# A change to a kernel

A Trainium2 kernel in raw Bass. Each change is traced through the code before it is run; then its result is given, and at the end why.

## The inputs

From the reference program:

~~~python
D_MODEL = 1024
BATCH = 1
SEQ = 256
DEPTH = 2
HY_WIDTH = 768
HY_EMB = 33
HY_FFN = 64
HY_FAST_DECAY_PCT = 0.3
HY_SLOW_DECAY_PCT = 1.5
HY_TARGET = 1e-2
HEAD_DIM = 64
ATT_GROUPS = ((128, 1), (512, 4), (2048, 16))
HEADS_PER_GROUP = 4
N_HEADS = HEADS_PER_GROUP * len(ATT_GROUPS)
ATT_WIDTH = N_HEADS * HEAD_DIM
ATT_OUT = HEADS_PER_GROUP * HEAD_DIM
ROPE_THETA = 10000.0
N_BRANCHES = 2
IN_SPLITS = (3 * HY_WIDTH, ATT_WIDTH, ATT_WIDTH, ATT_WIDTH, D_MODEL, D_MODEL)
IN_COLS = sum(IN_SPLITS)
N_EXPERTS = 16
N_GROUPS = 4
EXPERTS_PER_GROUP = N_EXPERTS // N_GROUPS
TOP_K = 2
D_EXPERT = 512
NORM_EPS = 1e-6
MASK_VALUE = -1e30
kernel_name = "hybrid_hyena_dilated_attn_grouped_moe_encoder"
_drawn_inputs = setup_inputs
def setup_inputs(seed: int = 0) -> dict:
    key = jax.random.key(seed)
    ks = iter(jax.random.split(key, 32))
    def nrm(shape, scale):
        return jax.random.normal(next(ks), shape, jnp.float32) * scale
    D, E, F = D_MODEL, N_EXPERTS, D_EXPERT
    C3 = 3 * HY_WIDTH
    return {
        "x": nrm((BATCH, SEQ, D), 1.0),
        "c": nrm((BATCH, D), 1.0),
        "norm1_g": 1.0 + nrm((DEPTH, D), 0.02),
        "norm2_g": 1.0 + nrm((DEPTH, D), 0.02),
        "w_ada": nrm((DEPTH, D, 6 * D), D ** -0.5),
        "b_ada": nrm((DEPTH, 6 * D), 0.02),
        "w_in": nrm((DEPTH, D, IN_COLS), D ** -0.5),
        "w_sc": nrm((DEPTH, 3, C3), 3 ** -0.5),
        "b_sc": nrm((DEPTH, C3), 0.02),
        "hf_w1": nrm((DEPTH, HY_EMB, HY_FFN), HY_EMB ** -0.5),
        "hf_b1": nrm((DEPTH, HY_FFN), 0.1),
        "hf_w2": nrm((DEPTH, HY_FFN, HY_FFN), HY_FFN ** -0.5),
        "hf_b2": nrm((DEPTH, HY_FFN), 0.1),
        "hf_w3": nrm((DEPTH, HY_FFN, HY_FFN), HY_FFN ** -0.5),
        "hf_b3": nrm((DEPTH, HY_FFN), 0.1),
        "hf_w4": nrm((DEPTH, HY_FFN, 2 * HY_WIDTH), 0.01),
        "hf_freq": 1.0 + nrm((DEPTH, HY_FFN), 0.01),
        "hy_bias": nrm((DEPTH, HY_WIDTH), 0.5),
        "w_br_h": nrm((DEPTH, HY_WIDTH, D), HY_WIDTH ** -0.5),
        "w_br_a": nrm((DEPTH, ATT_OUT, D), ATT_OUT ** -0.5),
        "w_out": nrm((DEPTH, D, D), D ** -0.5),
        "router_w": nrm((D, E), D ** -0.5),
        "router_bias": nrm((E,), 0.01),
        "moe_w1": nrm((DEPTH, E, D, F), D ** -0.5),
        "moe_w3": nrm((DEPTH, E, D, F), D ** -0.5),
        "moe_w2": nrm((DEPTH, E, F, D), F ** -0.5),
        "final_g": 1.0 + nrm((D,), 0.02),
    }
def setup_inputs(seed=0):
    import zlib
    import numpy as np
    out = dict(_drawn_inputs(seed))
    spreads = {}
    factors = {'hf_freq': 8.0, 'final_g': 2.796}
    for name, (base, spread) in spreads.items():
        noise = np.random.default_rng([zlib.crc32(name.encode()), seed]).standard_normal(out[name].shape)
        drawn = base * np.exp(spread * noise) if base else spread * noise
        out[name] = __import__('jax').numpy.asarray(drawn.astype(out[name].dtype))
    for name, factor in factors.items():
        out[name] = (out[name] * factor).astype(out[name].dtype)
    return out
~~~

## The kernel

This version passes the check below. Parts that the changes do not touch are left out, as marked.

~~~python
from collections import deque
from contextlib import ExitStack
import numpy as np
import concourse.bass as bass
from concourse import mybir
F32 = mybir.dt.float32
I32 = mybir.dt.int32
ALU = mybir.AluOpType
ACT = mybir.ActivationFunctionType
AX = mybir.AxisListType
P = 128
D = 1024
SEQ = 256
DEPTH = 2
NT = SEQ // P
ND = D // P
HY = 768
NH_CH = HY // P
NSC = 3 * NH_CH
EMB = 33
FFN = 64
HD = 64
HALF = HD // 2
GROUPS = 3
# ... lines 25 to 28 left out
DILATION = (1, 4, 16)
CLASSES = DILATION[1]
CLASS = SEQ // CLASSES
# ... lines 32 to 38 left out
NF = FE // P
# ... lines 40 to 49 left out
MOE = [(s, m, e) for s in range(STEPS) for m in range(3) for e in range(max(TILES[s]) + 1)]
# ... lines 51 to 71 stand in the diff
C_IOTA = C_TRI + P
# ... lines 73 to 82 left out
C_ALL = C_FOLD + NE
R_N1 = 0
R_WSC = R_N1 + ND
R_BSC = R_WSC + 3 * NSC
R_HYB = R_BSC + NSC
# ... lines 88 to 94 left out
TWOPI_LO = float(2.0 * np.pi - 6.28125)
PI_SAFE = 3.1415925
def constants():
    f64 = np.float64
# ... lines 99 to 116 stand in the diff
    tab[:, C_COS:C_COS + SEQ] = np.tile(np.cos(ang), (P // HALF, 1))
    tab[:, C_SIN:C_SIN + SEQ] = -np.tile(np.sin(ang), (P // HALF, 1))
    tab[:, C_SIN + SEQ:C_SIN + 2 * SEQ] = np.tile(np.sin(ang), (P // HALF, 1))
    row, j = np.arange(P) % CLASS, np.arange(CLASS)
    for t in range(NT):
# ... lines 122 to 124 left out
        near = (row[:, None] - j[None, :]) % (DILATION[2] // CLASSES) == 0
# ... lines 126 to 141 left out
    tab[:, C_UP:C_UP + EPG * EPG] = np.triu(np.ones((EPG, EPG)), 1).reshape(1, -1)
    tab[:, C_TWO:C_TWO + EPG] = TOP_K - 0.5 - np.arange(EPG)
    tab[:, C_ONCE:C_ONCE + EPG] = 0.5 - np.arange(EPG)
# ... lines 145 to 157 stand in the diff
            return ctx.enter_context(nc.sbuf_tensor(name, shape, dt))
        def sem(name):
            return ctx.enter_context(nc.semaphore(name))
        ring = [sb(f"ring{r}", [P, 8 * W]) for r in range(RING)]
        cst = sb("cst", [P, C_ALL])
        x = sb("x", [P, NT, D])
        xn = sb("xn", [P, NT, D])
        hT = sb("hT", [P, ND, SEQ])
        g2b = sb("g2b", [P, D])
        wide = sb("wide", [P, 5 * HY + 2 * NH_CH * SEQ + D + 2 * SEQ])
# ... lines 168 to 173 stand in the diff
        KX = hy[:, 4 * HY:5 * HY]
        x0T = hy[:, 5 * HY:5 * HY + NH_CH * SEQ].rearrange("p (c n) -> p c n", c=NH_CH)
        zvT = hy[:, 5 * HY + NH_CH * SEQ:5 * HY + 2 * NH_CH * SEQ].rearrange("p (c n) -> p c n", c=NH_CH)
        spare = hy[:, 5 * HY:5 * HY + 4 * W]
# ... lines 178 to 180 left out
        vrows = [sb(f"vrow{L}", [R_ALL, P]) for L in range(DEPTH)]
        brow = sb("brow", [DEPTH * 6 * ND, P])
        vTs = [sb(f"vT{L}", [P, R_ALL]) for L in range(DEPTH)]
        bT = sb("bT", [P, DEPTH, 6 * ND])
# ... lines 185 to 191 stand in the diff
        hw1 = sb("hw1", [EMB, DEPTH, FFN])
        hw2 = sb("hw2", [DEPTH * FFN, FFN])
        hw3 = sb("hw3", [DEPTH * FFN, FFN])
# ... lines 195 to 209 left out
        cut = [0]
        def region(size):
            a = area[:, cut[0]:cut[0] + size]
            cut[0] += size
            assert cut[0] <= AREA, cut[0]
# ... lines 215 to 223 stand in the diff
        acc_start = [region(W) for _ in range(2)]
        acc_main = [yatT[:, :, :].rearrange("p c n -> p (c n)"), acc_start[1]]
        cut[0] = 0
        qr = region(GROUPS * 2 * SEQ).rearrange("p (g x n) -> p g x n", g=GROUPS, x=2)
        kr = region(GROUPS * 2 * SEQ).rearrange("p (g x n) -> p g x n", g=GROUPS, x=2)
        v0 = region(NT * GW).rearrange("p (t n) -> p t n", t=NT)
# ... lines 230 to 235 stand in the diff
        ztok = xn[:, :, :].rearrange("p t d -> p (t d)")[:, 0:NT * HY].rearrange("p (t c) -> p t c", t=NT)
        sg = xn[:, :, :].rearrange("p t d -> p (t d)").rearrange("p (b t n) -> p b t n", b=2, t=NT)
        cut[0] = 0
# ... lines 239 to 241 left out
        cut[0] = 0
# ... lines 243 to 270 left out
        part = turned_in[:, ND * 32:].rearrange("p (t s) -> p t s", t=NT)
        better = [region(NT * NG * EPG * EPG).rearrange("p (a e f) -> p a e f", a=NT * NG, e=EPG) for _ in range(3)]
        ahead_g = [region(NT * NG * NG).rearrange("p (t g h) -> p t g h", t=NT, g=NG) for _ in range(3)]
        gscore, grank, chosen = [region(NT * NG).rearrange("p (t g) -> p t g", t=NT) for _ in range(3)]
        xT = hT[:, :, :].rearrange("p k n -> p (k n)").rearrange("p (t k s) -> p t k s", t=NT, k=ND)
        def row(i, tt):
# ... lines 277 to 283 stand in the diff
                return taps0[rows, b * HY + n * HW2:b * HY + (n + 1) * HW2]
            if b == 0:
                return g1b[rows, n * HW2:(n + 1) * HW2]
# ... lines 287 to 296 stand in the diff
        ones = cst[:, C_ONE:C_ONE + P]
        iota = cst[:, C_IOTA:C_IOTA + P]
        desc = cst[:, C_DESC:C_DESC + NE]
# ... lines 300 to 315 left out
        s_rest = sem("s_rest")
# ... lines 317 to 323 stand in the diff
        v_chain = sem("v_chain")
# ... lines 325 to 340 left out
        v_kt = sem("v_kt")
        p_ks = sem("p_ks")
        a_ks = sem("a_ks")
        v_kx = sem("v_kx")
# ... lines 345 to 347 left out
        v_hT = sem("v_hT")
# ... lines 349 to 354 stand in the diff
        a_v = sem("a_v")
# ... lines 356 to 450 left out
        def slot(L, kind, b, half=0):
# ... lines 452 to 454 left out
        for L, kind, b in blocks:
# ... lines 456 to 459 left out
        def released(L, kind, b, half):
# ... lines 461 to 477 left out
            if half == 0:
                return p_half, (L * STEPS + s) * 3 + m + 1
            return (p_up, (L * STEPS + s) * 2 + 1 + m) if m < 2 else (p_down, (L * STEPS + s + 1) * 2)
        def acc(L, n):
            return acc_main[n % 2] if n >= N_EARLY else (acc_next if L else acc_start)[n % 2]
        def spectra_after(L, c):
# ... lines 484 to 490 stand in the diff
            return range(4 * spot, 4 * spot + 4) if L + 1 < DEPTH and s == SPECTRA_STEP else ()
        def nyquist_in(L, s):
            return L + 1 < DEPTH and s == SPECTRA_STEP + 1
        def filter_bank(L, n):
            return bank[(5, 4 if L else 7)[n]]
# ... lines 496 to 500 left out
        def _(sp):
            sp.dma_start(zpos[0:EMB, :], t["zpos"]).then_inc(s_mlp, 16)
            sp.dma_start(hw1[:, :, :], t["hf_w1"].rearrange("l k n -> k l n")).then_inc(s_mlp, 16)
            for n, name in ((0, "hf_b1"), (3, "hf_freq")):
                sp.dma_start(hrow[n:n + 1, :], t[name].rearrange("(a l) n -> a (l n)", a=1)).then_inc(s_mlp, 16)
            for L, kind, b, half in loads:
# ... lines 507 to 524 left out
                elif kind == "moe":
# ... lines 526 to 532 left out
                    name, order = ("moe_w1", "moe_w3", "moe_w2")[m], "(k p) f -> p k f" if m == 2 else "(p k) f -> p k f"
                    part = slice(half * (NF if m == 2 else ND) // 2, (half + 1) * (NF if m == 2 else ND) // 2)
                    sp.dma_start(dst.rearrange("p (k f) -> p k f", f=D if m == 2 else FE)[:, part, :],
                                 t[name][L, experts[e], :, :].rearrange(order, p=P)[:, part, :]).then_inc(landing, 16)
# ... lines 537 to 541 left out
        @block.gpsimd
# ... lines 543 to 550 stand in the diff
                pool.dma_start(vrow[R_N1:R_WSC, :], t["norm1_g"][L, :].rearrange("(k p) -> k p", p=P)).then_inc(s_small, 16)
                pool.dma_start(vrow[R_WSC:R_BSC, :], t["w_sc"][L, :, :].rearrange("j (k p) -> (j k) p", p=P))\
                    .then_inc(s_small, 16)
                pool.dma_start(vrow[R_BSC:R_HYB, :], t["b_sc"][L, :].rearrange("(k p) -> k p", p=P)).then_inc(s_small, 16)
                pool.dma_start(vrow[R_HYB:R_ALL, :], t["hy_bias"][L, :].rearrange("(k p) -> k p", p=P)).then_inc(s_small, 16)
# ... lines 556 to 558 left out
            for L in range(DEPTH):
                if L == 0:
                    _, landing, value = slot(0, "in", 0)
                    pool.wait_ge(landing, value)
                    pool.dma_start(cst[:, C_IC:C_ALL], t["cst"][:, C_IC:C_ALL]).then_inc(s_rest, 16)
# ... lines 564 to 571 left out
                                   .to_broadcast([P, D])).then_inc(s_gbias, 16)
# ... lines 573 to 585 stand in the diff
            pool.wait_ge(s_out, 16 * NT)
        @block.tensor
        def _(pe):
            def mm(dst, lhsT, rhs, start, stop):
                return pe.matmul(dst, lhsT, rhs, start=start, stop=stop, skip_group_check=True)
            for L in range(DEPTH):
# ... lines 592 to 597 left out
                def ada_post(n, l=L):
                    pe.wait_ge(v_ada, l * N_ADA + n + 1)
                    part = acc(l, n)
                    if n // 2 in (2, 5):
                        q = (n // 2 == 5) * 2 + n % 2
# ... lines 603 to 609 stand in the diff
                        for k in range(ND):
                            last = mm(bank[6][half, (n // 2) * ND + k:(n // 2) * ND + k + 1], part[:, k::ND],
# ... lines 612 to 627 left out
                def transposes_to_h():
                    pe.wait_ge(v_xn, L + 1)
                    for k in range(ND):
                        for tt in range(NT):
                            last = pe.transpose(bank[k // 2][:, (k % 2) * SEQ + tt * P:(k % 2) * SEQ + (tt + 1) * P],
                                                xn[:, tt, k * P:(k + 1) * P], ident)
                        if k % 2:
                            last.then_inc(p_tr, 1)
# ... lines 636 to 670 stand in the diff
                    pe.wait_ge(s_mlp23, 16 * 2)
                    for s, w in ((1, hw2), (2, hw3)):
                        pe.wait_ge(a_fh, s)
# ... lines 674 to 680 stand in the diff
                    pe.wait_ge(v_c, 2)
# ... lines 682 to 687 left out
                    pe.transpose(bank[6][:, DEPTH * P:DEPTH * P + DEPTH * 6 * ND], brow[:, :],
                                 ident[0:DEPTH * 6 * ND, 0:DEPTH * 6 * ND]).then_inc(p_vec, 1)
                    pe.wait_ge(v_vec, 4)
                    ada_post(0)
                    ada_post(1)
# ... lines 693 to 702 stand in the diff
                    transposes_to_h()
                for c in range(NSC):
                    w = block_of("in", c // 4)
                    if c >= 4:
                        pe.wait_ge(v_u, L * NSC + c - 3)
                    for k in range(ND):
                        if c == 0 and k % 2 == 0:
                            pe.wait_ge(v_hT, L * 4 + k // 2 + 1)
                        last = mm(bank[c % 4][:, 0:SEQ], w[:, k, (c % 4) * P:(c % 4 + 1) * P], hT[:, k, :],
                                  k == 0, k == ND - 1)
# ... lines 713 to 720 stand in the diff
                    col = NSC * P + g * GW
# ... lines 722 to 725 left out
                    for xx in range(2):
                        for k in range(ND):
                            for hh in range(HPG):
                                a = o + hh * HD + xx * HALF
                                last = mm(bank[4 + g % 2][hh * HALF:(hh + 1) * HALF, xx * SEQ:(xx + 1) * SEQ],
                                          w[:, k, a:a + HALF], hT[:, k, :], k == 0, k == ND - 1)
# ... lines 732 to 744 stand in the diff
                    if u == 0:
                        pe.wait_ge(a_zt, (L + 1) * 4)
# ... lines 747 to 767 stand in the diff
# ... lines 768 to 787 left out
                pe.wait_ge(v_y, (L + 1) * NH_CH)
                mm(bank[1][:, 0:NE], ones, shift_sum, True, True).then_inc(p_sh, 1)
# ... lines 790 to 805 left out
                def scores(tt):
                    if tt:
                        pe.wait_ge(v_s, L * NT + tt)
                    for xx in range(2):
                        for hh in range(HPG):
                            rows = slice(hh * HALF, (hh + 1) * HALF)
                            mm(bank[hh][:, 0:SEQ], qr[rows, 0, xx, tt * P:(tt + 1) * P], kr[rows, 0, xx, :],
                               xx == 0, xx == 1)
                    for c in range(2):
                        part = slice((2 * tt + c) * CLASS, (2 * tt + c + 1) * CLASS)
                        for g in (1, 2):
                            for xx in range(2):
                                for hh in range(HPG):
                                    rows = slice(hh * HALF, (hh + 1) * HALF)
# ... lines 820 to 830 left out
                def values(u):
                    tt, hh = u // HPG, u % HPG
                    pe.wait_ge(a_pt, L * UNITS + u + 1)
                    rows, cols = slice(hh % 2 * HD, hh % 2 * HD + HD), slice(hh * HD, (hh + 1) * HD)
# ... lines 835 to 938 left out
                mm(bank[5][:, NE:2 * NE], ones, rb[oh][:, 0, :], False, True).then_inc(p_pos, 1)
                mm(bank[6][:, 0:NE], ones, rb[oh][:, 0, :], True, False)
                mm(bank[6][:, 0:NE], ones, rb[oh][:, 1, :], False, True).then_inc(p_cnt, 1)
# ... lines 942 to 995 left out
                def scatter(s):
# ... lines 997 to 999 left out
                    for tt in range(NT):
                        for h in range(2):
                            if tt == 0:
                                pe.wait_ge(v_yS, n * 2 + h + 1)
# ... lines 1004 to 1026 stand in the diff
                    if s:
# ... lines 1028 to 1042 left out
                with pe.If(over > 0):
# ... lines 1044 to 1049 left out
                    with pe.Fori(0, NE * TURNS) as i:
# ... lines 1051 to 1058 left out
                        for which in range(2):
                            for half in range(2):
                                pe.wait_ge(X["x_in"], i * 96 + 16 * (2 * which + half + 1))
# ... lines 1062 to 1071 left out
                        for half in range(2):
                            pe.wait_ge(X["x_in"], i * 96 + 16 * (5 + half))
# ... lines 1074 to 1087 left out
        def _(sc):
            sc.dma_start(cst[:, 0:C_CT], t["cst"][:, 0:C_CT]).then_inc(s_id, 16)
# ... lines 1090 to 1094 left out
            sc.dma_start(cst[:, C_CT:C_IC], t["cst"][:, C_CT:C_IC]).then_inc(s_tab, 16)
            sc.wait_ge(p_c, 1)
            sc.activation(stat[:, 0, 0:ND], bank[0][:, 0:ND], ACT.Sigmoid).then_inc(a_c, 1)
            for L in range(DEPTH):
                vT = vTs[L]
                def squares():
# ... lines 1101 to 1104 left out
                    sc.wait_ge(a_chain, L * 4 + 1)
# ... lines 1106 to 1112 stand in the diff
                if L == 0:
                    for s in range(3):
                        sc.wait_ge(v_fu, s + 1)
# ... lines 1116 to 1123 stand in the diff
                    sc.wait_ge(p_u, L * NSC + c + 1)
                    if c >= 2 * NH_CH + 1:
                        sc.wait_ge(v_u, L * NSC + c)
                    dst = x0T[:, c, :] if c < NH_CH else zvT[:, c - NH_CH, :] if c < 2 * NH_CH else tmp[:, 0:SEQ]
                    sc.activation(dst, bank[c % 4][:, 0:SEQ], ACT.Identity,
                                  bias=vT[:, R_BSC + c:R_BSC + c + 1],
                                  scale=vT[:, R_WSC + NSC + c:R_WSC + NSC + c + 1]).then_inc(a_u, 1)
                    for u in spectra_after(L, c):
                        spectrum_kept(u, L)
                for tt in range(NT):
                    for half in range(2):
                        sc.wait_ge(p_zt, L * 4 + 2 * tt + half + 1)
                        sc.activation(ztok[:, tt, half * HW2:(half + 1) * HW2],
                                      bank[tt * 2 + half][:, 0:HW2], ACT.Copy).then_inc(a_zt, 1)
# ... lines 1138 to 1188 left out
                def keep_part(tt):
                    sc.wait_ge(p_part, L * NT + tt + 1)
                    sc.activation(part[:, tt, :], bank[tt][:, 0:P], ACT.Copy).then_inc(a_part, 1)
# ... lines 1192 to 1282 left out
        def _(dv):
# ... lines 1284 to 1292 left out
            def link(ins):
                count[0] += 1
                ins.then_inc(v_chain, 1)
                dv.wait_ge(v_chain, count[0])
            for L in range(DEPTH):
                vT = vTs[L]
# ... lines 1299 to 1303 left out
                def ada_part(n, k, l=L, kind="ada"):
                    w, landing, value = slot(L, kind, n)
                    part, c = acc(l, n), cpad[:, k, 0:1]
# ... lines 1307 to 1314 left out
                    else:
                        dv.scalar_tensor_tensor(part, wk, c, part, ALU.mult, ALU.add).then_inc(v_ada, 1)
# ... lines 1317 to 1319 left out
                def ada_gate(n):
                    if n // 2 in (2, 5):
                        g = g1b if n // 2 == 2 else g2b
                        cols = slice((n % 2) * W, (n % 2 + 1) * W)
                        dv.wait_ge(s_gbias, (L + 1) * 32)
                        dv.wait_ge(p_mod, L * N_ADA + n + 1)
                        dv.tensor_tensor(g[:, cols], bank[7][:, :], g[:, cols], ALU.add).then_inc(v_mod, 1)
# ... lines 1327 to 1339 left out
                def angle(s):
# ... lines 1341 to 1347 stand in the diff
                    link(dv.scalar_tensor_tensor(fu, fk, -TWOPI_LO, fu, ALU.mult, ALU.add))
                    dv.tensor_scalar(fu, fu, PI_SAFE, -PI_SAFE, ALU.min, ALU.max).then_inc(v_fu, 1)
                def shift_and_scale(l):
                    dv.wait_ge(p_mod, l * N_ADA + N_EARLY)
                    cols = slice(0, 2 * ND)
                    link(dv.tensor_tensor(modT[:, cols], bank[0 if l else 6][:, cols], bT[:, l, cols], ALU.add))
                    dv.scalar_tensor_tensor(A1[:, :], modT[:, ND:2 * ND], 1.0, vTs[l][:, R_N1:R_N1 + ND],
# ... lines 1355 to 1385 stand in the diff
                    dv.tensor_copy(hvT[:, :], bank[4][:, 0:4]).then_inc(v_vec, 1)
# ... lines 1387 to 1403 left out
                                   bank[6][:, DEPTH * P:DEPTH * P + DEPTH * 6 * ND]).then_inc(v_vec, 1)
# ... lines 1405 to 1411 stand in the diff
                    norm(L * 2 + 1).then_inc(v_xn, 1)
                to_h()
                for c in range(NSC):
                    dv.wait_ge(a_u, L * NSC + c + 1)
# ... lines 1416 to 1422 left out
                    if c >= 2 * NH_CH:
                        link(last)
# ... lines 1425 to 1430 stand in the diff
                        ada_parts(4, 2 * (c - 2), 2 * (c - 2) + 2)
                    if c in (9, 13):
                        ada_gate(4 + (c - 9) // 4)
                def second_shift_and_scale():
                    dv.wait_ge(p_mod, L * N_ADA + 10)
                    cols = slice(3 * ND, 5 * ND)
# ... lines 1437 to 1463 left out
                def conv_product(u):
                    m, n = u // 2, u % 2
                    if u == 0:
                        dv.wait_ge(v_kx, (L + 1) * 2)
# ... lines 1468 to 1470 left out
                    cols = slice(n * HW2, (n + 1) * HW2)
# ... lines 1472 to 1475 left out
                    dv.tensor_tensor(ct[2], zr, Ks[:, m, cols], ALU.mult)
                    link(dv.tensor_tensor(ct[3], zs, kx, ALU.mult))
                    dv.tensor_tensor(Kr[:, m, cols], ct[0], ct[1], ALU.subtract)
# ... lines 1479 to 1486 stand in the diff
                    for hh in range(HPG):
# ... lines 1488 to 1494 left out
                    dv.tensor_scalar(stat[:, 2, part], stat[:, 0, part], -SCALE, None, ALU.mult).then_inc(v_s, 1)
# ... lines 1496 to 1501 left out
                dv.wait_ge(v_u, (L + 1) * NSC)
# ... lines 1503 to 1535 left out
                for q in range(4):
# ... lines 1537 to 1542 left out
                    for tt in range(NT):
                        dv.wait_ge(a_gate, L * 8 + 2 * q + tt + 1)
                        dv.wait_ge(p_br, L * 8 + 2 * q + tt + 1)
                        cols = slice((q % 2) * W, (q % 2 + 1) * W)
# ... lines 1547 to 1549 left out
                        else:
                            link(dv.tensor_tensor(mtmp, bank[2 + tt][:, :], sg[:, q % 2, tt, :], ALU.mult))
                            dv.tensor_tensor(merged[:, tt, cols], merged[:, tt, cols], mtmp, ALU.add).then_inc(v_br, 1)
                            dv.wait_ge(v_br, L * 8 + 2 * q + tt + 1)
                def add_to_x(n, tt):
                    dv.wait_ge(p_wo, L * 4 + 2 * n + tt + 1)
                    cols = slice(n * W, (n + 1) * W)
                    link(dv.tensor_tensor(mtmp, bank[2 * n + tt][:, :], g1b[:, cols], ALU.mult))
                    dv.tensor_tensor(x[:, tt, cols], x[:, tt, cols], mtmp, ALU.add).then_inc(v_wo, 1)
# ... lines 1559 to 1681 left out
                def accumulate(s):
                    n = L * STEPS + s
                    k = 0
                    for tt in range(NT):
                        for h in range(2):
                            cols = slice(h * W, (h + 1) * W)
# ... lines 1688 to 1695 left out
                for s in range(STEPS):
                    n = L * STEPS + s
                    if s < STEPS - 1:
                        select(s + 1)
# ... lines 1700 to 1706 stand in the diff
                    dv.wait_ge(p_up, n * 2 + 2)
# ... lines 1708 to 1715 left out
                    for h in range(2):
                        cols = slice(h * W, (h + 1) * W)
                        dv.wait_ge(p_down, n * 2 + h + 1)
                        dv.tensor_tensor(yS[:, cols], bank[6 + h][:, :], g2b[:, cols], ALU.mult).then_inc(v_yS, 1)
# ... lines 1720 to 1723 left out
                with dv.If(over > 0):
                    X = spill[L]
                    dv.tensor_tensor(rb[pos_], rb[pos_], both(capc), ALU.subtract).then_inc(X["x_acc"], 1)
                    dv.wait_ge(X["x_acc"], 1)
                    settle(dv)
                    with dv.Fori(0, NE) as e:
                        for b in range(TURNS):
# ... lines 1731 to 1736 left out
                            dv.tensor_scalar(colp, colp, float(b * P), None, ALU.subtract).then_inc(X["x_chain"], 1)
# ... lines 1738 to 1749 left out
                            for h in range(2):
                                cols = slice(h * W, (h + 1) * W)
# ... lines 1752 to 1754 left out
                            for tt in range(NT):
                                for h in range(2):
                                    cols = slice(h * W, (h + 1) * W)
# ... lines 1758 to 1789 left out
~~~

## The check

Each version is built for the chip and then run in the instruction-level simulator with its race detector on. The run must end, and the outputs must be finite and agree with the reference within bounds. A version can fail by a data race, a semaphore race, a deadlock, NaN or inf, wrong values, a read of memory that it has not written, or a refusal by the build. The simulator fills memory that was never written with NaN and refuses most reads of bytes that still belong to an earlier tile.

## Change 1, to the kernel above

~~~diff
--- before.py
+++ after.py
@@ -51,21 +51,24 @@
 TURNS = 2
 W = 512
 HW2 = HY // 2
+TAPS = SEQ + 1
+FOLD = P + 1
 SCALE = HD ** -0.5
 N_ADA = 6 * D // W
 IN_A = 9
 N_EARLY = 4
-FILTER_C = 0
+FILTER_C = 2
 TAPS_STEP, SPECTRA_STEP = 3, 5
 EXTRA_LAST = 3
 RING = 6
 C_ID = 0
 C_ONE = C_ID + P
 C_CT = C_ONE + P
-C_ST = C_CT + NT * SEQ
-C_IC = C_ST + NT * SEQ
-C_IS = C_IC + NT * SEQ
-C_COS = C_IS + NT * SEQ
+C_ST = C_CT + NT * P
+C_IC = C_ST + NT * P
+C_IS = C_IC + NT * FOLD
+C_NYQ = C_IS + NT * FOLD
+C_COS = C_NYQ + FOLD
 C_SIN = C_COS + SEQ
 C_MASK = C_SIN + 2 * SEQ
 C_TRI = C_MASK + NT * KEYS
@@ -99,18 +102,20 @@
     tab = np.zeros((P, C_ALL), f64)
     tab[:, C_ID:C_ID + P] = np.eye(P)
     tok = np.arange(SEQ)
-    fr = np.arange(SEQ)
-    cos = np.cos(2 * np.pi * ((tok[:, None] * fr[None, :]) % (2 * SEQ)) / (2 * SEQ))
-    sin = np.sin(2 * np.pi * ((tok[:, None] * fr[None, :]) % (2 * SEQ)) / (2 * SEQ))
-    sin[:, 0] = (-1.0) ** tok
-    wt = np.full(SEQ, 2.0)
-    wt[0] = 1.0
-    for t in range(NT):
-        rows = slice(t * P, (t + 1) * P)
-        tab[:, C_CT + t * SEQ:C_CT + (t + 1) * SEQ] = cos[rows]
-        tab[:, C_ST + t * SEQ:C_ST + (t + 1) * SEQ] = sin[rows]
-        tab[:, C_IC + t * SEQ:C_IC + (t + 1) * SEQ] = (cos * wt).T[rows] / (2 * SEQ)
-        tab[:, C_IS + t * SEQ:C_IS + (t + 1) * SEQ] = (sin * wt).T[rows] / (2 * SEQ)
+    at, back, g = np.arange(P) + 0.5, np.arange(FOLD), np.arange(P)
+    for m in range(NT):
+        w = 2 * np.pi * (2 * g + m) / (2 * SEQ)
+        fc, fs = np.cos(at[:, None] * w[None, :]), np.sin(at[:, None] * w[None, :])
+        ic, js = (2 * f(w[:, None] * back[None, :]) / (2 * SEQ) for f in (np.cos, np.sin))
+        if m == 0:
+            fs[:, 0] = (-1.0) ** np.arange(P)
+            ic[0] /= 2
+            js[0] = 0.0
+        tab[:, C_CT + m * P:C_CT + (m + 1) * P] = fc
+        tab[:, C_ST + m * P:C_ST + (m + 1) * P] = fs
+        tab[:, C_IC + m * FOLD:C_IC + (m + 1) * FOLD] = ic
+        tab[:, C_IS + m * FOLD:C_IS + (m + 1) * FOLD] = js
+    tab[0, C_NYQ:C_NYQ + FOLD] = -(-1.0) ** back / (2 * SEQ)
     f32 = np.float32
     inv = f32(10000.0) ** (-np.arange(HALF, dtype=f32) / f32(HALF))
     ang = (tok.astype(f32)[None, :] * inv[:, None]).astype(f64)
@@ -145,13 +150,17 @@
     tab[:, C_FOLD:C_FOLD + NE] = np.arange(P)[:, None] % 32 == np.arange(NE)[None, :]
     t = np.linspace(0.0, 1.0, SEQ, dtype=f32).astype(f64)
     deltas = np.linspace(np.log(1e-2) / 1.5, np.log(1e-2) / 0.3, HY, dtype=f32).astype(f64)
-    dec = np.exp(-t[:, None] * np.abs(deltas)[None, :])
-    decay = dec.reshape(NT, P, HY).transpose(1, 0, 2)
+    steps = np.arange(P)
+    taps = np.stack([np.stack([steps, SEQ - 1 - steps]), np.stack([steps + 1, SEQ - steps])])
+    dec = np.exp(-np.append(t, 0.0)[taps][..., None] * np.abs(deltas))
+    dec[taps == SEQ] = 0.0
+    decay = dec.transpose(2, 0, 1, 3)
     bands = (EMB - 1) // 2
     ww = (f32(2.0 * np.pi) * tok.astype(f32)[:, None] / f32(SEQ))
     ff = np.linspace(1e-4, bands - 1, bands, dtype=f32)[None, :]
+    order = np.concatenate([np.arange(P + 1), np.arange(SEQ - 1, P - 1, -1)])
     zz = np.concatenate([t[:, None], np.cos((ff * ww).astype(f64)), -np.sin((ff * ww).astype(f64))], axis=1)
-    return (tab.astype(f32), np.ascontiguousarray(decay.astype(f32)), np.ascontiguousarray(zz.T.astype(f32)))
+    return (tab.astype(f32), np.ascontiguousarray(decay.astype(f32)), np.ascontiguousarray(zz[order].T.astype(f32)))
 def trunk_kernel(nc, t, out):
     with ExitStack() as ctx:
         def sb(name, shape, dt=F32):
@@ -168,6 +177,8 @@
         hy = wide[:, 0:5 * HY + 2 * NH_CH * SEQ]
         g1b = wide[:, 5 * HY + 2 * NH_CH * SEQ:5 * HY + 2 * NH_CH * SEQ + D]
         yatT = wide[:, 5 * HY + 2 * NH_CH * SEQ + D:].rearrange("p (c n) -> p c n", c=2)
+        attended = yatT.rearrange("p c n -> p (c n)")
+        zpos = attended[:, 0:TAPS]
         extra = [wide[:, r * 8 * W:(r + 1) * 8 * W] for r in range(2)]
         Kr = hy[:, 0:2 * HY].rearrange("p (m c) -> p m c", m=2)
         Ks = hy[:, 2 * HY:4 * HY].rearrange("p (m c) -> p m c", m=2)
@@ -185,7 +196,7 @@
         b2 = sb("b2", [P, DEPTH, 2, ND])
         n2 = sb("n2", [P, DEPTH, ND])
         hvT = sb("hvT", [DEPTH * FFN, 4])
-        fh = sb("fh", [DEPTH * FFN, SEQ])
+        fh = sb("fh", [DEPTH * FFN, TAPS])
         modT = sb("modT", [P, 6 * ND])
         A1 = sb("A1", [P, ND])
         A2 = sb("A2", [P, ND])
@@ -215,9 +226,8 @@
             return a
         decays = [region(2 * NT * HY).rearrange("p (b t c) -> p b t c", b=2, t=NT),
                   hy[:, 5 * HY:].rearrange("p (b t c) -> p b t c", b=2, t=NT)]
-        fu = region(SEQ)
-        fk = region(SEQ)
-        zpos = yatT[:, 0, :]
+        fu = region(TAPS)
+        fk = region(TAPS)
         taps0 = region(2 * HY)
         tmp = region(SEQ)
         cut[0] = AREA - 2 * W
@@ -230,6 +240,7 @@
         v12 = region(CLASSES * GW).rearrange("p (r n) -> p r n", r=CLASSES)
         turned = v12[:, 0:2, :].rearrange("p r n -> p (r n)").rearrange("p (x n) -> p x n", x=2)
         crossed = v12[:, 2:4, :].rearrange("p r n -> p (r n)").rearrange("p (x n) -> p x n", x=2)
+        folded = kr.rearrange("p g x n -> p (g x n)").rearrange("p (c h n) -> p c h n", c=NH_CH, h=2)
         ct = [region(HW2) for _ in range(4)]
         acc_next = [area[:, cut[0] - (b + 1) * W:cut[0] - b * W] for b in range(2)]
         pT = region(KEYS)
@@ -277,7 +288,6 @@
             a = rt_at + (i * NT + tt) * NE
             return area[:, a:a + NE + 4]
         fing = g1b
-        attended = yatT.rearrange("p c n -> p (c n)")
         def hw4(l, b, n):
             rows = slice(l * FFN, (l + 1) * FFN)
             if l == 0:
@@ -287,10 +297,11 @@
             return (attended, turned_in)[n][rows, 0:HW2]
         bank = [ctx.enter_context(nc.psum_tensor(f"bank{i}", [P, 512], F32)) for i in range(8)]
         ident = cst[:, C_ID:C_ID + P]
-        ctab = cst[:, C_CT:C_CT + NT * SEQ].rearrange("p (t f) -> p t f", t=NT)
-        stab = cst[:, C_ST:C_ST + NT * SEQ].rearrange("p (t f) -> p t f", t=NT)
-        ictab = cst[:, C_IC:C_IC + NT * SEQ].rearrange("p (t f) -> p t f", t=NT)
-        istab = cst[:, C_IS:C_IS + NT * SEQ].rearrange("p (t f) -> p t f", t=NT)
+        ctab = cst[:, C_CT:C_CT + NT * P].rearrange("p (m f) -> p m f", m=NT)
+        stab = cst[:, C_ST:C_ST + NT * P].rearrange("p (m f) -> p m f", m=NT)
+        ictab = cst[:, C_IC:C_IC + NT * FOLD].rearrange("p (m i) -> p m i", m=NT)
+        istab = cst[:, C_IS:C_IS + NT * FOLD].rearrange("p (m i) -> p m i", m=NT)
+        nyquist = cst[0:1, C_NYQ:C_NYQ + FOLD]
         rcos = cst[:, C_COS:C_COS + SEQ]
         rsin = cst[:, C_SIN:C_SIN + 2 * SEQ]
         tri = cst[:, C_TRI:C_TRI + P]
@@ -317,7 +328,8 @@
         s_mlp = sem("s_mlp")
         s_mlp23 = sem("s_mlp23")
         s_small = sem("s_small")
-        s_filter = sem("s_filter")
+        s_taps = sem("s_taps")
+        s_decay = sem("s_decay")
         s_gbias = sem("s_gbias")
         s_out = sem("s_out")
         s_fing = sem("s_fing")
@@ -349,6 +361,7 @@
         p_u = sem("p_u")
         a_u = sem("a_u")
         v_u = sem("v_u")
+        v_fold = sem("v_fold")
         p_qk = sem("p_qk")
         v_qk = sem("v_qk")
         p_v = sem("p_v")
@@ -484,7 +497,7 @@
             u = 4 + 2 * (c - FILTER_C)
             return range(u, u + 2) if L == 0 and c >= FILTER_C and u < 8 else ()
         def nyquist_after(L, c):
-            return L == 0 and c == FILTER_C + 2
+            return L == 0 and c == FILTER_C + 4
         def taps_in(L, s, spot):
             return range(4 * spot, 4 * spot + 4) if L + 1 < DEPTH and s == TAPS_STEP else ()
         def spectra_in(L, s, spot):
@@ -543,8 +556,8 @@
         def _(pool):
             pool.dma_start(hw2[:, :], t["hf_w2"].rearrange("l k n -> (l k) n")).then_inc(s_mlp23, 16)
             pool.dma_start(hw3[:, :], t["hf_w3"].rearrange("l k n -> (l k) n")).then_inc(s_mlp23, 16)
-            pool.dma_start(taps0[0:FFN, :], t["hf_w4"][0, :, :]).then_inc(s_filter, 16)
-            pool.dma_start(decays[0][:, 0, :, :], t["decay"]).then_inc(s_filter, 16)
+            pool.dma_start(taps0[0:FFN, :], t["hf_w4"][0, :, :]).then_inc(s_taps, 16)
+            pool.dma_start(decays[0], t["decay"]).then_inc(s_decay, 16)
             pool.dma_start(brow[:, :], t["b_ada"].rearrange("l (k p) -> (l k) p", p=P)).then_inc(s_small, 16)
             for L in range(DEPTH):
                 vrow = vrows[L]
@@ -573,13 +586,13 @@
                 pool.wait_ge(p_br, (L + 1) * 8)
                 settle(pool)
                 if L + 1 < DEPTH:
-                    pool.dma_start(decays[1][:, 0, :, :], t["decay"]).then_inc(s_filter, 16)
+                    pool.dma_start(decays[1], t["decay"]).then_inc(s_decay, 16)
                     pool.wait_ge(p_lg, L + 1)
                     settle(pool)
                     for b in range(2):
                         for n in range(2):
                             pool.dma_start(hw4(1, b, n), t["hf_w4"][1, :, b * HY + n * HW2:b * HY + (n + 1) * HW2])\
-                                .then_inc(s_filter, 16)
+                                .then_inc(s_taps, 16)
             pool.wait_ge(p_up, DEPTH * STEPS * 2)
             settle(pool)
             pool.dma_start(fing, t["final_g"].rearrange("(a n) -> a n", a=1).to_broadcast([P, D])).then_inc(s_fing, 16)
@@ -603,7 +616,7 @@
                         if q >= 1:
                             pe.wait_ge(v_mod, l * 4 + q)
                         elif l == 0:
-                            pe.wait_ge(v_kx, 2)
+                            pe.wait_ge(a_ks, 8)
                         mm(bank[7][:, :], ones, part, True, True).then_inc(p_mod, 1)
                     elif n // 2 in (3, 4):
                         half = slice(n % 2 * 64, n % 2 * 64 + 64)
@@ -636,35 +649,27 @@
                 def taps(u, l):
                     if u == 0:
                         pe.wait_ge(a_fh, 3)
-                        pe.wait_ge(s_filter, (2, 7)[l] * 16)
-                    b, lt, n = 1 - u // (2 * NT), u // 2 % NT, u % 2
+                        pe.wait_ge(s_taps, (1, 5)[l] * 16)
+                    b, lt, n = u // (2 * NT), u // 2 % NT, u % 2
                     if u >= 2:
-                        pe.wait_ge(v_kt, l * 10 + u - 1)
-                    mm(filter_bank(l, n)[:, 0:HW2], fh[l * FFN:(l + 1) * FFN, lt * P:(lt + 1) * P],
+                        pe.wait_ge(v_kt, l * 12 + u - 1)
+                    first = (0, FOLD)[lt] if b == 0 else (1, P)[lt]
+                    mm(filter_bank(l, n)[:, 0:HW2], fh[l * FFN:(l + 1) * FFN, first:first + P],
                        hw4(l, b, n), True, True).then_inc(p_kt, 1)
                 def spectrum(u, l):
                     b, m, n = u // 4, u // 2 % 2, u % 2
                     if u < 2:
-                        pe.wait_ge(v_kt, (l + 1) * 10)
+                        pe.wait_ge(v_kt, (l + 1) * 12)
                         pe.wait_ge(s_tab, 16)
                     else:
                         pe.wait_ge(a_ks, l * 8 + u - 1)
-                    for lt in range(NT):
-                        last = mm(filter_bank(l, n)[:, 0:HW2], (ctab, stab)[b][:, lt, m * P:(m + 1) * P],
-                                  decays[l][:, b, lt, n * HW2:(n + 1) * HW2], lt == 0, lt == NT - 1)
-                    last.then_inc(p_ks, 1)
-                def nyquist(l):
-                    pe.wait_ge(a_ks, (l + 1) * 8)
-                    for n in range(2):
-                        for lt in range(NT):
-                            last = mm(filter_bank(l, n)[0:1, 0:HW2], stab[:, lt, 0:1],
-                                      decays[l][:, 0, lt, n * HW2:(n + 1) * HW2], lt == 0, lt == NT - 1)
-                    last.then_inc(p_ks, 1)
+                    mm(filter_bank(l, n)[:, 0:HW2], (ctab, stab)[b][:, m, :],
+                       decays[l][:, b, (m + b) % 2, n * HW2:(n + 1) * HW2], True, True).then_inc(p_ks, 1)
                 if L == 0:
                     pe.wait_ge(s_id, 16)
                     pe.wait_ge(s_mlp, 16 * N_MLP)
                     pe.transpose(bank[4][:, 0:4], hrow, ident[0:4, 0:4]).then_inc(p_hv, 1)
-                    mm(bank[7][:, 0:SEQ], hw1[:, :, :].rearrange("k l n -> k (l n)"), zpos[0:EMB, :], True, True)\
+                    mm(bank[7][:, 0:TAPS], hw1[:, :, :].rearrange("k l n -> k (l n)"), zpos[0:EMB, :], True, True)\
                         .then_inc(p_fil, 1)
                     pe.wait_ge(s_c, 16)
                     pe.transpose(bank[0][:, 0:ND], crow, ident[0:ND, 0:ND]).then_inc(p_c, 1)
@@ -674,7 +679,7 @@
                         settle(pe)
                         for l in range(DEPTH):
                             rows = slice(l * FFN, (l + 1) * FFN)
-                            last = mm(bank[7][rows, 0:SEQ], w[rows, :], fh[rows, :], True, True)
+                            last = mm(bank[7][rows, 0:TAPS], w[rows, :], fh[rows, :], True, True)
                         last.then_inc(p_fil, 1)
                     for u in range(8):
                         taps(u, 0)
@@ -693,10 +698,6 @@
                     ada(2)
                     transposes_to_h()
                     ada_post(2)
-                    spectrum(0, 0)
-                    spectrum(1, 0)
-                    spectrum(2, 0)
-                    spectrum(3, 0)
                     ada(3)
                     ada_post(3)
                 else:
@@ -713,8 +714,6 @@
                     last.then_inc(p_u, 1)
                     for u in spectra_after(L, c):
                         spectrum(u, L)
-                    if nyquist_after(L, c):
-                        nyquist(L)
                     if c in (7, 11, 15):
                         ada_post(4 + (c - 7) // 4)
                 def project(g):
@@ -732,13 +731,13 @@
                     last.then_inc(p_qk, 1)
                 def conv_turn():
                     pe.wait_ge(v_kx, (L + 1) * 2)
-                    pe.wait_ge(v_u, (L + 1) * NSC)
+                    pe.wait_ge(v_fold, (L + 1) * NH_CH)
                     for tt in range(NT):
                         for half in range(2):
                             for j in range(3):
                                 c = half * 3 + j
                                 last = pe.transpose(bank[tt * 2 + half][:, j * P:(j + 1) * P],
-                                                    zvT[:, c, tt * P:(tt + 1) * P], ident)
+                                                    folded[:, c, tt, :], ident)
                             last.then_inc(p_zt, 1)
                 def conv_spectrum(u):
                     m, n = u // 2, u % 2
@@ -747,21 +746,21 @@
                     if u >= 2:
                         pe.wait_ge(v_z, L * 4 + u - 1)
                     for s, tab in enumerate((ctab, stab)):
-                        for tt in range(NT):
-                            last = mm(bank[2 * (u % 2) + s][:, 0:HW2], tab[:, tt, m * P:(m + 1) * P],
-                                      ztok[:, tt, n * HW2:(n + 1) * HW2], tt == 0, tt == NT - 1)
+                        last = mm(bank[2 * (u % 2) + s][:, 0:HW2], tab[:, m, :],
+                                  ztok[:, (m + s) % 2, n * HW2:(n + 1) * HW2], True, True)
                     last.then_inc(p_z, 1)
                 def conv_back(c):
                     if c == 0:
                         pe.wait_ge(v_z, (L + 1) * 4)
                     if c >= 4:
                         pe.wait_ge(v_y, L * NH_CH + c - 3)
-                    q = 0
-                    for spec, tab in ((Kr, ictab), (Ks, istab)):
-                        for m in range(2):
-                            last = mm(bank[c % 4][:, 0:SEQ], spec[:, m, c * P:(c + 1) * P], tab[:, m, :],
-                                      q == 0, q == 3)
-                            q += 1
+                    part = slice(c * P, (c + 1) * P)
+                    even, odd = bank[c % 4][:, 0:FOLD], bank[c % 4][:, SEQ:SEQ + FOLD]
+                    mm(even, Kr[:, 0, part], ictab[:, 0, :], True, False)
+                    mm(even, Ks[:, 1, part], istab[:, 1, :], False, False)
+                    mm(even, Ks[0:1, 0, part], nyquist, False, True)
+                    mm(odd, Ks[:, 0, part], istab[:, 0, :], True, False)
+                    last = mm(odd, Kr[:, 1, part], ictab[:, 1, :], False, True)
                     last.then_inc(p_y, 1)
                 pe.wait_ge(v_kx, (L + 1) * 2)
                 project(0)
@@ -1004,23 +1003,19 @@
                             if n:
                                 pe.wait_ge(v_acc, (n - 1) * 4 + k + 1)
                             if L + 1 < DEPTH and k == 2 and s + 1 in (TAPS_STEP, TAPS_STEP + 1):
-                                pe.wait_ge(v_kt, (L + 1) * 10 + 4 * (s + 2 - TAPS_STEP))
+                                pe.wait_ge(v_kt, (L + 1) * 12 + 4 * (s + 2 - TAPS_STEP))
                             if L + 1 < DEPTH and k == 2 and s + 1 in (SPECTRA_STEP, SPECTRA_STEP + 1):
                                 pe.wait_ge(a_ks, (L + 1) * 8 + 4 * (s + 2 - SPECTRA_STEP))
-                            if k == 2 and nyquist_in(L, s + 1):
-                                pe.wait_ge(v_kx, (L + 2) * 2)
                             k += 1
                             mm(bank[2 + 2 * tt + h][:, :], selT[:, tt * P:(tt + 1) * P],
                                yS[:, h * W:(h + 1) * W], True, True).then_inc(p_sc, 1)
                 def next_filter(s, spot):
-                    if taps_in(L, s, spot) or spectra_in(L, s, spot) or (spot == 0 and nyquist_in(L, s)):
+                    if taps_in(L, s, spot) or spectra_in(L, s, spot):
                         pe.wait_ge(v_acc, (L * STEPS + s - 1 + spot) * 4)
                     for u in taps_in(L, s, spot):
                         taps(u, L + 1)
                     for u in spectra_in(L, s, spot):
                         spectrum(u, L + 1)
-                    if spot == 0 and nyquist_in(L, s):
-                        nyquist(L + 1)
                 pe.wait_ge(a_xn, L + 1)
                 gather(0)
                 for s in range(STEPS):
@@ -1106,7 +1101,7 @@
                     sc.activation(rs[:, :], ss[:, :], ACT.Sqrt, bias=eps[:, :]).then_inc(a_sq, 1)
                 def spectrum_kept(u, l):
                     b, m, n = u // 4, u // 2 % 2, u % 2
-                    sc.wait_ge(p_ks, l * 9 + u + 1)
+                    sc.wait_ge(p_ks, l * 8 + u + 1)
                     sc.activation((Kr, Ks)[b][:, m, n * HW2:(n + 1) * HW2], filter_bank(l, n)[:, 0:HW2], ACT.Copy)\
                       .then_inc(a_ks, 1)
                 sc.wait_ge(v_layer, L + 1)
@@ -1116,8 +1111,6 @@
                         sc.activation(fh[:, :], fu, ACT.Sin).then_inc(a_fh, 1)
                     sc.wait_ge(s_x, 16 * NT)
                     squares()
-                    for u in range(4):
-                        spectrum_kept(u, 0)
                 else:
                     squares()
                 for c in range(NSC):
@@ -1341,7 +1334,7 @@
                     dv.wait_ge(p_fil, s + 1)
                     if s:
                         dv.wait_ge(a_fh, s)
-                    link(dv.tensor_scalar(fu, bank[7][:, 0:SEQ], hvT[:, s:s + 1], hvT[:, 3:4], ALU.add, ALU.mult))
+                    link(dv.tensor_scalar(fu, bank[7][:, 0:TAPS], hvT[:, s:s + 1], hvT[:, 3:4], ALU.add, ALU.mult))
                     link(dv.tensor_scalar(fk, fu, INV2PI, MAGIC, ALU.mult, ALU.add))
                     link(dv.tensor_scalar(fk, fk, MAGIC, None, ALU.subtract))
                     link(dv.scalar_tensor_tensor(fu, fk, -TWOPI_HI, fu, ALU.mult, ALU.add))
@@ -1355,31 +1348,24 @@
                                             ALU.add, ALU.mult).then_inc(v_A1, 1)
                     dv.wait_ge(v_A1, l + 1)
                 def decayed(u, l):
-                    decay = decays[l]
-                    b, lt, n = 1 - u // (2 * NT), u // 2 % NT, u % 2
+                    b, lt, n = u // (2 * NT), u // 2 % NT, u % 2
                     if u == 0:
-                        dv.wait_ge(s_filter, (2, 7)[l] * 16)
+                        dv.wait_ge(s_decay, (l + 1) * 16)
                     dv.wait_ge(p_kt, l * 8 + u + 1)
-                    cols = slice(n * HW2, (n + 1) * HW2)
-                    dv.tensor_tensor(decay[:, b, lt, cols], filter_bank(l, n)[:, 0:HW2], decay[:, 0, lt, cols], ALU.mult)\
-                      .then_inc(v_kt, 1)
-                    if u == 2 * NT:
-                        dv.wait_ge(v_kt, l * 10 + 2)
-                        link(dv.memset(decay[0:1, 1, 0, :], 0.0))
-                def directions(l):
-                    decay = decays[l]
-                    dv.wait_ge(v_kt, l * 10 + 8)
-                    dv.tensor_tensor(decay[:, 0, :, :], decay[:, 0, :, :], decay[:, 1, :, :], ALU.add).then_inc(v_kt, 1)
-                    dv.wait_ge(v_kt, l * 10 + 9)
-                    dv.scalar_tensor_tensor(decay[:, 1, :, :], decay[:, 1, :, :], -2.0, decay[:, 0, :, :],
-                                            ALU.mult, ALU.add).then_inc(v_kt, 1)
+                    taps = decays[l][:, b, lt, n * HW2:(n + 1) * HW2]
+                    dv.tensor_tensor(taps, filter_bank(l, n)[:, 0:HW2], taps, ALU.mult).then_inc(v_kt, 1)
+                def butterfly(l, half):
+                    d = decays[l]
+                    a, b = ((d[:, 0, :, :], d[:, 1, :, :]), (d[:, :, 0, :], d[:, :, 1, :]))[half]
+                    dv.wait_ge(v_kt, l * 12 + 8 + 2 * half)
+                    dv.tensor_tensor(a, a, b, ALU.add).then_inc(v_kt, 1)
+                    dv.wait_ge(v_kt, l * 12 + 9 + 2 * half)
+                    dv.scalar_tensor_tensor(b, b, -2.0, a, ALU.mult, ALU.add).then_inc(v_kt, 1)
                 def nyquist_row(l):
                     dv.wait_ge(a_ks, (l + 1) * 8)
-                    dv.wait_ge(p_ks, (l + 1) * 9)
                     link(dv.tensor_copy(KX[:, :], Kr[:, 0, :]))
-                    for n in range(2):
-                        last = dv.tensor_copy(KX[0:1, n * HW2:(n + 1) * HW2], filter_bank(l, n)[0:1, 0:HW2])
-                    last.then_inc(v_kx, 1)
+                    dv.tensor_copy(KX[0:1, :], Ks[0:1, 0, :]).then_inc(v_kx, 1)
+                    dv.wait_ge(v_kx, l * 2 + 1)
                     dv.memset(Ks[0:1, 0, :], 0.0).then_inc(v_kx, 1)
                 if L == 0:
                     dv.wait_ge(p_hv, 1)
@@ -1405,7 +1391,6 @@
                     dv.wait_ge(v_vec, 4)
                     norm(1).then_inc(v_xn, 1)
                     ada_copy(2)
-                    directions(0)
                     ada_copy(3)
                     shift_and_scale(0)
                 else:
@@ -1425,6 +1410,13 @@
                         z = zvT[:, c - 2 * NH_CH, :]
                         last = dv.tensor_tensor(z, z, dst, ALU.mult)
                     last.then_inc(v_u, 1)
+                    if c >= 2 * NH_CH:
+                        dv.wait_ge(v_u, L * NSC + c + 1)
+                        pair = folded[:, c - 2 * NH_CH, :, :]
+                        dv.tensor_tensor(pair[:, 0, :], z[:, 0:P], z[:, SEQ - 1:P - 1:-1], ALU.add)
+                        dv.tensor_tensor(pair[:, 1, :], z[:, 0:P], z[:, SEQ - 1:P - 1:-1], ALU.subtract).then_inc(v_fold, 1)
+                    if L == 0 and c < 2:
+                        butterfly(0, c)
                     if c and nyquist_after(L, c - 1):
                         nyquist_row(L)
                     if c >= 2:
@@ -1479,8 +1471,12 @@
                     dv.tensor_tensor(Ks[:, m, cols], ct[2], ct[3], ALU.add).then_inc(v_z, 1)
                 def conv_out(c):
                     dv.wait_ge(p_y, L * NH_CH + c + 1)
-                    link(dv.scalar_tensor_tensor(zvT[:, c, :], zvT[:, c, :], vT[:, R_HYB + c:R_HYB + c + 1],
-                                                 bank[c % 4][:, 0:SEQ], ALU.mult, ALU.add))
+                    even, odd = bank[c % 4][:, 0:FOLD], bank[c % 4][:, SEQ:SEQ + FOLD]
+                    near, far, hyb = zvT[:, c, 0:P], zvT[:, c, P:SEQ], vT[:, R_HYB + c:R_HYB + c + 1]
+                    dv.scalar_tensor_tensor(near, near, hyb, even[:, 1:FOLD], ALU.mult, ALU.add)
+                    link(dv.scalar_tensor_tensor(far, far, hyb, even[:, P - 1::-1], ALU.mult, ALU.add))
+                    dv.tensor_tensor(near, near, odd[:, 1:FOLD], ALU.add)
+                    link(dv.tensor_tensor(far, far, odd[:, P - 1::-1], ALU.subtract))
                     dv.tensor_tensor(x0T[:, c, :], x0T[:, c, :], zvT[:, c, :], ALU.mult).then_inc(v_y, 1)
                 def softmax(tt):
                     part = slice(tt * HPG, (tt + 1) * HPG)
@@ -1700,7 +1696,8 @@
                     for u in taps_in(L, s, 0):
                         decayed(u, L + 1)
                     if L + 1 < DEPTH and s == TAPS_STEP + 1:
-                        directions(L + 1)
+                        butterfly(L + 1, 0)
+                        butterfly(L + 1, 1)
                     if nyquist_in(L, s):
                         nyquist_row(L + 1)
                     dv.wait_ge(a_sil, n + 1)
~~~

### Trace

1. Hunks in order.
- Constants: TAPS=257, FOLD=129, FILTER_C 0 to 2, table offsets shrink, C_NYQ is new.
- `constants()`: half-sample cos/sin tables by parity, nyquist row; decay becomes [128,2,2,768]; zz is reordered to 257 columns.
- Buffers: `zpos` is 257 columns of `attended`; `fh`, `fu`, `fk` 257; `folded` aliases `kr`.
- Semaphores: `s_filter` splits into `s_taps` and `s_decay`; `v_fold` is new.
- Helpers: `nyquist_after` moves to FILTER_C+4. The lines of `spectra_after` in that hunk are context, unchanged.
- Pool: full decay loads, new semaphores.
- PE: `ada_post` waits `a_ks` 8; `taps` order and v_kt base 12; `spectrum` is one matmul per unit; `nyquist` is removed; `spectrum(0..3, 0)` are removed before the c loop; conv_turn, conv_spectrum and conv_back are folded.
- ACT: p_ks base 8; the `for u in range(4)` of `spectrum_kept` is removed.
- DVE: `decayed`, `butterfly`, `nyquist_row`, folding at c>=12, conv_out with reversed reads.

2. Forward table algebra. With a=i+0.5 and w=2πk/512, the mirror point 255-i sits at 256-a, so cos picks up (-1)^k and sin picks up -(-1)^k. Even k therefore takes cos of the sum and sin of the difference; odd k swaps them. `(m + s) % 2` selects 0,1 for m=0 and 1,0 for m=1. At k=256 the sine row is (-1)^i on the difference, which is `fs[:, 0]` with plane 1. It agrees.

3. Tap columns. `order` is 0..128, then 255..128: 129+128=257. Forward planes begin at column 0 (taps 0..127) and 129 (255..128). Backward planes begin at 1 (taps 1..128) and 128 (128, 255, ..., 129). The decay taps for the last are 256-i, and `dec[taps == SEQ] = 0.0` kills i=0, whose column 128 holds a finite value. The last column read is 255 of 257.

4. Space and aliases. The first area layout is 3072+257+257+1536+256=5378 words. Does `tmp` run into `acc_start` at AREA-1024? The attention layout reaches at least 1536+1536+512+1024+1536=6144 before `pT`, and `pT` adds KEYS. AREA and KEYS are in left-out lines, so this closes only if KEYS is at least 258. One matmul of 257 columns into bank 7 fits 512 fp32.

5. Tap producers and v_kt, layer 0. `taps(0)` waits `a_fh` 3 and `s_taps` 16, the single hf_w4 load. `decayed(0)` waits `s_decay` 16. Eight units bring v_kt to 8. `butterfly(0, 0)` at DVE c=0 waits 8 and adds two, giving 10; `butterfly(0, 1)` at c=1 waits 10 and gives 12. Each second instruction waits for the first through 9 and 11. Hence `spectrum` u<2, waiting for 12, could run from c=2 on, which matches FILTER_C=2.

6. Which units does the c loop issue? `u = 4 + 2 * (c - FILTER_C)` with FILTER_C=2:
- c=0,1: below FILTER_C, empty.
- c=2: u=4, range(4,6).
- c=3: u=6, range(6,8).
- c=4: u=8, empty, and so for every later c.

Units 0 to 3 come from neither side of this loop. Before the change, PE called `spectrum(0, 0)` through `spectrum(3, 0)` between `ada_post(2)` and `ada(3)`, with ACT keeping four units after `squares()`. Both groups are deleted.

7. Could units 0..3 be issued elsewhere? The other printed caller is `next_filter`, with L+1, and it sits after the whole c loop. The c loops of PE and ACT are printed around their `spectra_after` calls, and the helpers left out before them concern ada and squares. An earlier call for layer 0 would also need v_kt at 12, which DVE reaches only inside its own c loop. No such call is visible.

8. The waits at c=2. PE issues the c=2 projection, increments p_u to 3, then enters `spectrum(4, 0)`. Since u=4 is not below 2, it executes `pe.wait_ge(a_ks, l * 8 + u - 1)`, that is a_ks>=3. Only `spectrum_kept` increments a_ks, and its value is 0. ACT at c=2 writes x0T chunk 2, increments a_u, then enters `spectrum_kept(4, 0)`: `sc.wait_ge(p_ks, l * 8 + u + 1)`, p_ks>=5. Only PE's `spectrum` increments p_ks, also at 0. PE waits for ACT and ACT waits for PE, with neither able to supply a first increment.

9. DVE during this. It finishes c=2 from a_u=3 and may go on with ada work, but at c=3 it waits a_u>=4, which ACT never gives. It owns no increment of a_ks or p_ks. The hang does not depend on timing.

10. Even without the circular wait, the totals disagree: four units would leave a_ks at 4, while `nyquist_row(0)` and `ada_post` wait for 8, and Kr (units 0..3, b=0) would never be written for layer 0. `nyquist_after` at c=6 fits eight units over c=2..5, so the schedule was moved in one place only.

11. Remaining places, briefly. `folded` occupies area words 1536..3071, inside `decays[0]`; its first write is at c=12, after the intended last spectrum read, which `nyquist_row` orders through a_ks 8. In conv_back, even occupies columns 0..128 and odd 256..384 of one bank. The Trainium skill's PSUM page says a new group's start clears the whole bank's written bits on the quadrants it writes, but no data; even's three matmuls are complete in issue order before odd starts, so the even sums survive. Reads such as `even[:, P - 1::-1]` give columns 127..0, matching far n=128..255 as back 127..0. The inverse's nyquist row has its operand Ks[0:1] with K=1 on both sides.

12. Could something fail before c=2? The 257-column sine input is written by `angle` and ordered by v_fu; the butterflies touch only `decays[0]`, after all eight taps. Nothing found there. Ranking: the mutual wait between PE on a_ks 3 and ACT on p_ks 5 in layer 0 is certain on every schedule and comes before any output. The forecast is a deadlock.

Verdict before the run: it deadlocks (chance of passing: 2 in 100).

### Result

The version deadlocked.

~~~text
DeadlockException: Deadlock detected!
simulate(): machine quiescent with 56 timeline(s) still parked — deadlock:
  core 0 I-1197: parked on SemWait { wait: SyncWait { sync_type: semaphore, id: 179, ant_name: Some("p_br"), wait_mode: sem_ge_imm, wait_value: Some(8), wait_reg: None }, receive_overhead_ns: 8 }
  core 0 I-1363: parked on SemWait { wait: SyncWait { sync_type: semaphore, id: 149, ant_name: Some("a_ks"), wait_mode: sem_ge_imm, wait_value: Some(3), wait_reg: None }, receive_overhead_ns: 29 }
  core 0 I-6079: parked on SemWait { wait: SyncWait { sync_type: semaphore, id: 148, ant_name: Some("p_ks"), wait_mode: sem_ge_imm, wait_value: Some(5), wait_reg: None }, receive_overhead_ns: 8 }
[cut]
~~~

## Trying a fix

Steps 6 and 8 found it: `a_ks` at 3 (I-1363) is PE's wait, `p_ks` at 5 (I-6079) ACT's. `p_br` at 8 (I-1197) is Pool's wait behind them; the message is cut there. The repair must issue units 0 to 3 within columns 2 to 5.

~~~diff
--- before.py
+++ after.py
@@ -495,5 +495,5 @@
             return acc_main[n % 2] if n >= N_EARLY else (acc_next if L else acc_start)[n % 2]
         def spectra_after(L, c):
-            u = 4 + 2 * (c - FILTER_C)
+            u = 2 * (c - FILTER_C)
             return range(u, u + 2) if L == 0 and c >= FILTER_C and u < 8 else ()
         def nyquist_after(L, c):
~~~

PE and ACT share the helper, so both take units 0 to 7 in pairs at c=2 to 5. Units 0 and 1 wait only for `v_kt` 12, supplied by DVE at c=1, and `s_tab`. `a_ks` reaches 8 before `ada_post(4)` and `nyquist_row` at c=7. The remaining risk is later: `folded` shares `kr`, and the order of its reads against the rotated keys rests partly on left-out lines. A pass is likely. Chance of passing: 88 in 100.

The patched version passed the check.

The run confirms the cure in the simulator; the patched version was not run on a chip. Nothing the change set out to do is given up, and no wait is added. One phrase in the cause is too strict: "must issue units 0 to 3 within columns 2 to 5". Column 6 would do as well, since PE first waits for `a_ks` 8 in `ada_post(4)`, after the spectra of column 7.

## Why change 1 failed

The code gives the deciding rule: a wait needs an increment that does not itself depend on that wait. Before the change, units 0 to 3 ran ahead of the loop, so its start at unit 4 found its counts supplied. On a chip (not run) the circular waits cannot be met either; the Trainium skill's page on debugging hangs lists unsatisfiable semaphore waits as a cause.

The trace in hindsight. The forecast was right, and steps 6 and 8 decided it.

Step 3 is false in "The last column read is 255 of 257": the second forward plane starts at `FOLD` = 129 and reads to column 256, still in bounds.

Step 4 does not support "closes only if KEYS is at least 258": the need is AREA of at least 5378 + 1024 = 6402, and the printed regions give only a lower bound on AREA, whose value is in left-out lines. The patched version keeps this layout, which settles the doubt for the check.

Step 7 rested partly on left-out helpers; the parked waits show that units 0 to 3 had not all run before the loop. The totals and the missing `Kr` of step 10 are further effects of the same line and are gone in the patched version. Step 10 is wrong in "the schedule was moved in one place only": `FILTER_C`, the offset in `nyquist_after` and the deleted calls all moved it, and the offset 4 in `spectra_after` was left behind. The pass also bears out the folding and bank reasoning of step 11, and the order of `folded` against the keys that the try left open, for the simulator only.

To carry over. When a change removes prologue calls that handled the first units of a numbered sequence, recompute the first index the loop now issues and check that each count it waits for can be reached by increments that do not themselves depend on that wait.
